# Transformer layer with bidirectional gated linear attention and product-key expert retrieval

A Trainium2 kernel in raw Bass, and a series of changes to it. Each change is traced through the code, then its result is given.

The kernel runs one layer in stages: modulation, projections, the decay factors of a two-direction gated linear attention, the attention, the output mix, retrieval scores with top-k, and two sweeps over the experts. Each stage opens a block with one instruction stream per engine: SP issues the main loads and stores, PE multiplies into PSUM, and ACT, the vector engine and gpsimd do the element work. In the large projections and the expert products the matrix operands are split into a high and a low `F32R` part and multiplied in three products. Buffers stand at hand-chosen offsets and are reused from stage to stage. Within a block the order between engines comes from counted semaphores, with drains or further waits between dependent instructions on one engine.

## The inputs

The reference program's inputs, by name, type and shape:

~~~text
x: float32 [1, 1024, 1024]
c: float32 [1, 1024]
w_mod: float32 [1, 1024, 6144]
b_mod: float32 [1, 6144]
g_pre_mix: float32 [1, 1024]
g_post_mix: float32 [1, 1024]
w_in: float32 [1, 1024, 2080]
w_alpha_f: float32 [1, 16, 256]
b_alpha_f: float32 [1, 256]
w_alpha_b: float32 [1, 16, 256]
b_alpha_b: float32 [1, 256]
g_gla_head: float32 [1, 512]
w_pool: float32 [1, 4, 128, 128]
pool_scale: float32 [1, 512]
w_out: float32 [1, 1024, 1024]
g_pre_ffn: float32 [1, 1024]
g_post_ffn: float32 [1, 1024]
w_peer_q: float32 [1, 1024, 2048]
peer_sub_keys: float32 [1, 8, 2, 128, 128]
peer_u: float32 [1, 16384, 1024]
peer_v: float32 [1, 16384, 1024]
~~~

## The kernel

This version passes the check below. Parts that the changes do not touch are left out, as marked.

~~~python
from contextlib import ExitStack
import numpy as np
import concourse.bass as bass
from concourse import mybir
F32 = mybir.dt.float32
F32R = mybir.dt.float32r
U32 = mybir.dt.uint32
ALU = mybir.AluOpType
ACT = mybir.ActivationFunctionType
AX = mybir.AxisListType.X
P = 128
D = 1024
S = 1024
KC = D // P
TT = S // P
HALF = 512
N_MOD = 6
EPS = 1e-6
GLA_HEADS, GLA_DK, GLA_DV = 4, 64, 128
PAIRS = GLA_HEADS // 2
CHUNK = 64
NCHUNK = S // CHUNK
TAU = 16.0
RANK = 16
WINDOWS = (2, 4, 8, 16)
PAD = WINDOWS[-1] // 2
HEADS, NKEYS, TOPK = 8, 128, 16
QTILES = 2 * HEADS
TOK = 16
GTOK = P // 2
BLOCK_STEPS = GTOK // TOK
STEPS = TT * HEADS
LOWEST = -3.0e38
VECS = [("b_mod", N_MOD * KC), ("g_pre_mix", KC), ("g_post_mix", KC), ("b_alpha_f", PAIRS),
        ("b_alpha_b", PAIRS), ("g_gla_head", GLA_HEADS), ("pool_scale", 4), ("g_pre_ffn", KC), ("g_post_ffn", KC)]
VCOL = {}
for _name, _n in VECS:
    VCOL[_name] = (sum(n for _, n in VCOL.values()), _n)
NVEC = sum(n for _, n in VECS)
MOD_TILES = N_MOD * KC
MOD_FIRST = 2 * KC
MOD_LOAD = 2
MOD_PER_PAIR = 5
QKRP = 12
def split_hi(act, hi, raw):
    return act.activation(hi, raw, ACT.Copy)
def split_lo(dve, lo, raw, hi):
    return dve.tensor_tensor(lo, raw, hi.bitcast(F32), ALU.subtract)
# ... lines 49 to 59 left out
def layer(nc, t_in, out):
    g = Layer(nc, t_in, out)
    with ExitStack() as ctx:
        def sem(name):
            return ctx.enter_context(nc.semaphore(name))
        def small(name, shape, dt=F32):
            return ctx.enter_context(nc.sbuf_tensor(name, shape, dt))
        g.sem = sem
        g.x1_d = nc.dram_tensor("x1_d", (TT, P, D), F32, kind="Internal").ap()
        g.s_d = nc.dram_tensor("s_d", (TT * HEADS, P, 2, NKEYS), F32, kind="Internal").ap()
        g.act_d = nc.dram_tensor("act_d", (NKEYS, P, S), F32, kind="Internal").ap()
        g.gate_d = nc.dram_tensor("gate_d", (S // GTOK, P, NKEYS, GTOK), F32, kind="Internal").ap()
# ... lines 72 to 94 left out
        with nc.psum_tensor("mix0", [P, D], F32) as mix0, nc.psum_tensor("mix1", [P, D], F32) as mix1:
# ... lines 96 to 124 left out
def modulation(g):
# ... lines 126 to 144 left out
    with nc.psum_tensor("tp_a0", [P, S], F32) as tp0, nc.psum_tensor("tp_a1", [P, S], F32) as tp1, nc.Block() as block:
        tp = [tp0, tp1]
        @block.sync
        def _(sp):
            sp.dma_start(g.silu_row[:], i["c"].to_broadcast([P, D])).then_inc(c_in, 16)
            for t in range(TT):
                sp.dma_start(x[:, t, :], i["x"][t * P:(t + 1) * P, :]).then_inc(x_in[t], 16)
            sp.dma_start(g.vecs[:], i["vecs"]).then_inc(vecs_in, 16)
            sp.dma_start(g.consts[:], i["consts"]).then_inc(consts_in, 16)
            for s in range(early // MOD_LOAD):
                tiles = slice(s * MOD_LOAD, (s + 1) * MOD_LOAD)
                sp.dma_start(w_mod[:, tiles, :], i["w_mod"][tiles].rearrange("n p d -> p n d")).then_inc(w_mod_in[s], 16)
            sp.wait_ge(cols_ready, 1)
            for n in range(2):
                sp.dma_start(g.w_raw[n][:], i["w_qkrp"][n]).then_inc(g.w_raw_in[n], 16)
        @block.scalar
        def _(act):
            act.wait_ge(c_in, 16)
            act.activation(g.silu_row[:], g.silu_row[:], ACT.Silu).then_inc(silu_ready, 1)
            for t in range(TT):
                act.wait_ge(x_in[t], 16)
                if t:
                    act.wait_ge(ssq_ready, t)
                act.activation(junk[:], x[:, t, :], ACT.Square, accum_out=g.ssq[:, t:t + 1]).then_inc(ssq_ready, 1)
            act.wait_ge(ssq_ready, TT)
            act.wait_ge(eps_ready, 1)
            act.activation(g.rstd[:, 0:TT], g.ssq[:, 0:TT], ACT.Sqrt, scale=1.0 / D, bias=g.eps[:]).then_inc(root_ready, 1)
            act.wait_ge(cols_ready, 1)
            modulate_transposed(g, "a", x, hf, tp, g.scale1, g.mod[:, 0:KC], sems, act, None, None)
            for n in range(2):
                act.wait_ge(g.w_raw_in[n], 16)
                split_hi(act, g.w_hi[n][:], g.w_raw[n][:]).then_inc(g.w_hi_ready, 1)
# ... lines 177 to 203 left out
        def _(pe):
            pe.wait_ge(consts_in, 16)
            pe.wait_ge(xn_ready, 1)
            modulate_transposed(g, "a", x, hf, tp, None, None, sems, None, None, pe)
def projections(g):
# ... lines 209 to 226 left out
    POOL_AT = {2: 0, 4: 1, 6: 2}
    ROWS_AT = {4: 0, 6: 1, 7: 2}
# ... lines 229 to 233 left out
    VP = KC * HALF // D
    LOADS = QKRP + 2 * 1 + VP
    with nc.psum_tensor("acc_b0", [P, S], F32) as acc0, nc.psum_tensor("acc_b1", [P, S], F32) as acc1, \
            nc.psum_tensor("rows", [P, HALF], F32) as rows, \
# ... lines 238 to 241 left out
        def _(sp):
            late = i["w_mod"].rearrange("n p d -> p n d")
            sp.dma_start(w_mod[:], late[:, early:early + MOD_PER_PAIR, :]).then_inc(w_mod_in, 16)
            with sp.Fori(1, QKRP // 2) as r:
                for s in range(2):
                    sp.wait_ge(lo_ready, (r - 1) * 2 + s + 1)
                    sp.dma_start(raw[s][:], i["w_qkrp"][r * 2 + s]).then_inc(raw_in[s], 16)
                sp.wait_ge(mod_done, r)
                sp.dma_start(w_mod[:], late[:, bass.ds(early + r * MOD_PER_PAIR, MOD_PER_PAIR), :]).then_inc(w_mod_in, 16)
            for n in range(QKRP, QKRP + 1 + VP):
                sp.wait_ge(lo_ready, n - 1)
                src = i["w_rank"] if n == QKRP else i["w_v"][n - QKRP - 1]
                sp.dma_start(raw[n % 2][:], src).then_inc(raw_in[n % 2], 16)
            sp.wait_ge(tile_done, QKRP)
            sp.dma_start(w_pool[:], i["w_pool"]).then_inc(pool_in, 16)
            sp.dma_start(edges[:], i["edges"]).then_inc(pool_in, 16)
# ... lines 258 to 405 left out
def decays(g):
# ... lines 407 to 412 left out
    e_inv = g.at("e_inv", 104, [P, PAIRS, S])
    e_end = g.at("e_end", 112, [P, PAIRS, S])
    g.q_dec = [g.at(f"q_dec{d}", (187, 144)[d], [P, PAIRS, S]) for d in range(2)]
    g.k_inv = [g.at(f"k_inv{d}", 128 + 24 * d, [P, PAIRS, S]) for d in range(2)]
    g.k_end = [g.at(f"k_end{d}", 136 + 24 * d, [P, PAIRS, S]) for d in range(2)]
    g.gamma = g.at("gamma", 168, [P, 2, PAIRS, NCHUNK])
    soft = [g.at(f"softplus{n}", 169 + 8 * n, [P, PAIRS, S]) for n in range(2)]
    w_alpha = g.at("w_alpha", 185, [P, GLA_HEADS * GLA_DK])
    consts_in, weights_in = sem("reset_in"), sem("small_w_in")
    logits, logit_out, ln_ready, scan_ready, tail_ready, exps_ready, k_end_done = (sem(n) for n in (
        "logits", "logit_out", "ln_ready", "scan_ready", "tail_ready", "exps_ready", "k_end_done"))
    with ExitStack() as banks:
        lps = [banks.enter_context(nc.psum_tensor(f"logit{n}", [P, S], F32)) for n in range(PAIRS)]
        block = banks.enter_context(nc.Block())
        flat = lambda a: a[:].rearrange("p a b -> p (a b)")
        chunks = lambda a, pair: a[:, pair, :].rearrange("p (n c) -> p n c", c=CHUNK)
        last_of = lambda a, pair: chunks(a, pair)[:, :, CHUNK - 1:CHUNK]
        @block.sync
        def _(sp):
            sp.dma_start(w_alpha[:], i["w_alpha"]).then_inc(weights_in, 16)
            sp.dma_start(reset[:], i["reset"]).then_inc(consts_in, 16)
        @block.tensor
        def _(pe):
            pe.wait_ge(weights_in, 16)
            for d in range(2):
                if d:
                    pe.wait_ge(logit_out, 1)
                rows = slice(64 * d, 64 * d + RANK)
                for pair in range(PAIRS):
                    for half in range(2):
                        cols = slice(half * HALF, (half + 1) * HALF)
                        last = pe.matmul(lps[pair][:, cols], w_alpha[rows, pair * P:(pair + 1) * P], g.za[rows, cols],
                                         start=True, stop=True)
                last.then_inc(logits, 1)
        @block.scalar
        def _(act):
            def softplus(d):
                act.wait_ge(logit_out, d + 1)
                if d:
                    act.wait_ge(scan_ready, d)
                act.activation(flat(soft[0]), flat(la), ACT.Abs)
                act.drain()
                act.activation(flat(soft[0]), flat(soft[0]), ACT.Exp, scale=-1.0)
                act.drain()
                act.activation(flat(soft[1]), flat(soft[0]), ACT.Ln, bias=1.0).then_inc(ln_ready, 1)
            softplus(0)
            for d in range(2):
                act.wait_ge(scan_ready, d + 1)
                for pair in range(PAIRS):
                    act.activation(g.gamma[:, d, pair, :], last_of(prefix, pair).squeeze(2), ACT.Exp, scale=1.0 / TAU)
                act.wait_ge(tail_ready, d + 1)
                b = prefix if d == 0 else e_end
                act.activation(flat(e_q), flat(b), ACT.Exp, scale=1.0 / TAU).then_inc(exps_ready, 1)
                act.activation(flat(e_inv), flat(b), ACT.Exp, scale=-1.0 / TAU).then_inc(exps_ready, 1)
                act.drain()
                if d == 0:
                    softplus(1)
                act.activation(flat(e_end), flat(tail), ACT.Exp, scale=1.0 / TAU).then_inc(exps_ready, 1)
        @block.gpsimd
        def _(pool):
            pool.wait_ge(exps_ready, 3)
            keys = g.z[:, 2:4, :].rearrange("p a b -> p (a b)")
            pool.tensor_tensor(flat(g.k_end[0]), keys, flat(e_end), ALU.mult).then_inc(k_end_done, 1)
        @block.vector
        def _(dve):
            def logit(d):
                bias = g.vec("b_alpha_f" if d == 0 else "b_alpha_b")
                dve.wait_ge(logits, d + 1)
                for pair in range(PAIRS):
                    last = dve.tensor_scalar(la[:, pair, :], lps[pair][:], bias[:, pair:pair + 1], None, ALU.add)
                last.then_inc(logit_out, 1)
            logit(0)
            dve.wait_ge(consts_in, 16)
            for d in range(2):
                dve.wait_ge(logit_out, d + 1)
                dve.wait_ge(ln_ready, d + 1)
                dve.scalar_tensor_tensor(flat(la), flat(la), 0.0, flat(soft[1]), ALU.min, ALU.subtract)
                dve.drain()
                for pair in range(PAIRS):
                    last = dve.tensor_tensor_scan(prefix[:, pair, :], reset[:], la[:, pair, :], 0.0, ALU.mult, ALU.add)
                last.then_inc(scan_ready, 1)
                dve.drain()
                for pair in range(PAIRS):
                    total = last_of(prefix, pair).to_broadcast([P, NCHUNK, CHUNK])
                    if d == 0:
                        last = dve.tensor_tensor(chunks(tail, pair), total, chunks(prefix, pair), ALU.subtract)
                    else:
                        dve.wait_ge(exps_ready, 3)
                        dve.tensor_tensor(tail[:, pair, :], prefix[:, pair, :], la[:, pair, :], ALU.subtract)
                        dve.wait_ge(k_end_done, 1)
                        dve.drain()
                        last = dve.tensor_tensor(chunks(e_end, pair), total, chunks(tail, pair), ALU.subtract)
                last.then_inc(tail_ready, 1)
                if d == 0:
                    logit(1)
                q, k = g.z[:, 0:2, :].rearrange("p a b -> p (a b)"), g.z[:, 2:4, :].rearrange("p a b -> p (a b)")
                dve.wait_ge(exps_ready, 3 * d + 1)
                dve.scalar_tensor_tensor(flat(g.q_dec[d]), q, GLA_DK ** -0.5, flat(e_q), ALU.mult, ALU.mult)
                dve.wait_ge(exps_ready, 3 * d + 2)
                dve.tensor_tensor(flat(g.k_inv[d]), k, flat(e_inv), ALU.mult)
                dve.drain()
            dve.wait_ge(exps_ready, 6)
            dve.tensor_tensor(flat(g.k_end[1]), k, flat(e_end), ALU.mult)
def attention(g):
    nc, i, sem = g.nc, g.i, g.sem
    g.o = g.at("o", 0, [P, TT, GLA_HEADS * GLA_DV])
    k_tok = [g.at(f"k_tok{d}", 68 + 8 * d, [P, TT, PAIRS * P]) for d in range(2)]
    state = g.at("state", 84, [P, 2, PAIRS, NCHUNK, GLA_DV])
    scores = [g.at(f"scores{n}", 169 + 0.5 * n, [P, P]) for n in range(4)]
    kt_ps, kt_out, upd_ps, upd_done, sc_ps, sc_out, o_ps_done, o_out = (sem(n) for n in (
        "kt_ps", "kt_out", "upd_ps", "upd_done", "sc_ps", "sc_out", "o_done", "o_out"))
    o_ssq, o_root, o_rstd = sem("o_ssq"), sem("o_root"), sem("o_rstd")
# ... lines 525 to 528 left out
    with ExitStack() as banks:
        bank = lambda name: banks.enter_context(nc.psum_tensor(name, [P, 4, P], F32))
# ... lines 531 to 538 left out
        def _(sp):
            for n in range(WO_RING):
                sp.dma_start(g.wo_raw[n][:], i["w_out"][:, MIX_ORDER[n], :]).then_inc(g.wo_in[n], 16)
        @block.tensor
        def _(pe):
# ... lines 544 to 551 left out
            for n in range(steps):
# ... lines 553 to 563 left out
                last.then_inc(upd_ps, 1)
            def score(n):
                t, head = n // GLA_HEADS, n % GLA_HEADS
                pair, keys = head // 2, slice(GLA_DK * (head % 2), GLA_DK * (head % 2 + 1))
                cols = slice(t * P, (t + 1) * P)
                if n >= 2:
                    pe.wait_ge(sc_out, n - 1)
                for d in range(2):
                    last = pe.matmul(sps[n % 2][:, d, :], g.k_inv[d][keys, pair, cols], g.q_dec[d][keys, pair, cols],
                                     start=True, stop=True)
                last.then_inc(sc_ps, 1)
# ... lines 575 to 629 left out
        def _(act):
            for t in range(TT):
                act.wait_ge(o_ps_done, t + 1)
                for head in range(GLA_HEADS):
                    n = t * GLA_HEADS + head
                    if n:
                        act.wait_ge(o_ssq, n)
                    act.activation(junk[:], ops[t % 2][head % 2][:, head // 2, :], ACT.Square,
                                   accum_out=g.ssq[:, n:n + 1]).then_inc(o_ssq, 1)
                act.wait_ge(o_ssq, (t + 1) * GLA_HEADS)
                cols = slice(t * GLA_HEADS, (t + 1) * GLA_HEADS)
                act.activation(g.rstd[:, cols], g.ssq[:, cols], ACT.Sqrt, scale=1.0 / GLA_DV, bias=g.eps[:]).then_inc(o_root, 1)
                act.wait_ge(o_rstd, t + 1)
                for head in range(GLA_HEADS):
                    n = t * GLA_HEADS + head
                    last = act.activation(g.o[:, t, head * GLA_DV:(head + 1) * GLA_DV], ops[t % 2][head % 2][:, head // 2, :],
                                          ACT.Copy, scale=g.rstd[:, n:n + 1])
                last.then_inc(o_out, 1)
MIX_ORDER = (4, 5, 6, 7, 0, 1, 2, 3)
WO_RING = 4
def mix_out(g):
# ... lines 651 to 669 left out
    with ExitStack() as banks:
        otp = [banks.enter_context(nc.psum_tensor(f"otp{n}", [P, KC, P], F32)) for n in range(2)]
# ... lines 672 to 675 left out
        def _(sp):
            for n in range(WO_RING, KC):
                sp.wait_ge(wo_lo_ready, n - WO_RING + 1)
                sp.dma_start(raw[n % WO_RING][:], i["w_out"][:, MIX_ORDER[n], :]).then_inc(wo_in[n % WO_RING], 16)
            sp.wait_ge(ot_ps, GLA_HEADS)
            for t in range(TT):
                if t >= 2:
                    sp.wait_ge(xn_done, t - 1)
                    sp.wait_ge(x1_stored[t % 2], 16 * (t // 2))
                sp.dma_start(xt[t % 2][:], i["x"][t * P:(t + 1) * P, :]).then_inc(xt_in[t % 2], 16)
                if t == 2:
                    sp.wait_ge(wo_lo_ready, KC)
                    for s in range(2):
                        sp.dma_start(g.wq_raw[s][:], i["w_q"][s]).then_inc(g.wq_in[s], 16)
                if t >= 1:
                    sp.wait_ge(x1_ready, t)
                    sp.dma_start(g.x1_d[t - 1], xt[(t - 1) % 2][:]).then_inc(x1_stored[(t - 1) % 2], 16)
            sp.wait_ge(x1_ready, TT)
            sp.dma_start(g.x1_d[TT - 1], xt[(TT - 1) % 2][:]).then_inc(x1_stored[(TT - 1) % 2], 16)
            for s in range(2):
                sp.wait_ge(x1_stored[s], 16 * TT // 2)
        @block.gpsimd
        def _(pool):
            for n in range(KC - GLA_HEADS):
                k = MIX_ORDER[n]
                pool.wait_ge(m_hi_ready, n + 1)
                split_lo(pool, m_lo[:, k, :], g.z[:, 4 + k, :], m_hi[:, k, :]).then_inc(pooled_lo, 1)
        @block.scalar
        def _(act):
            for n, k in enumerate(MIX_ORDER):
                act.wait_ge(wo_in[n % WO_RING], 16 * (n // WO_RING + 1))
                split_hi(act, wo_hi[:, k, :], raw[n % WO_RING][:]).then_inc(wo_hi_ready, 1)
                if k < GLA_HEADS:
                    act.wait_ge(mf_ready, k + 1)
                split_hi(act, m_hi[:, k, :], mf[k][:] if k < GLA_HEADS else g.z[:, 4 + k, :]).then_inc(m_hi_ready, 1)
            def modulate(t):
                act.wait_ge(xt_ps, t + 1)
# ... lines 713 to 720 left out
            for t in range(TT):
                act.wait_ge(mixed, t + 1)
                act.activation(junk[:], mps[t % 2][:], ACT.Square, accum_out=g.ssq[:, 2 * t:2 * t + 1]).then_inc(act_self, 1)
                act.wait_ge(act_self, 2 * t + 1)
                act.activation(g.rstd[:, 2 * t:2 * t + 1], g.ssq[:, 2 * t:2 * t + 1], ACT.Sqrt, scale=1.0 / D,
                               bias=g.eps[:]).then_inc(mix_root, 1)
                act.wait_ge(x1_ready, t + 1)
                act.activation(junk[:], xt[t % 2][:], ACT.Square, accum_out=g.ssq[:, 2 * t + 1:2 * t + 2]).then_inc(act_self, 1)
                act.wait_ge(act_self, 2 * t + 2)
                act.activation(g.rstd[:, 2 * t + 1:2 * t + 2], g.ssq[:, 2 * t + 1:2 * t + 2], ACT.Sqrt, scale=1.0 / D,
                               bias=g.eps[:]).then_inc(x1_root, 1)
                if t:
                    modulate(t - 1)
                if t in (3, 4):
                    split_query(g, act, t - 3)
            modulate(TT - 1)
        @block.vector
        def _(dve):
            def split_wo(n, k):
                dve.wait_ge(wo_hi_ready, n + 1)
                split_lo(dve, wo_lo[:, k, :], raw[n % WO_RING][:], wo_hi[:, k, :]).then_inc(wo_lo_ready, 1)
            for k in range(GLA_HEADS):
                split_wo(k, MIX_ORDER[k])
                dve.wait_ge(ot_ps, k + 1)
                dve.scalar_tensor_tensor(mf[k][:], flat(otp[k % 2]), g.vec("g_gla_head")[:, k:k + 1], g.z[:, 4 + k, :],
                                         ALU.mult, ALU.mult).then_inc(mf_ready, 1)
            for k in range(GLA_HEADS):
                n = MIX_ORDER.index(k)
                split_wo(n, k)
                dve.wait_ge(m_hi_ready, n + 1)
                split_lo(dve, m_lo[:, k, :], mf[k][:], m_hi[:, k, :]).then_inc(heads_lo, 1)
            def modulated(t):
                dve.wait_ge(a_hi_ready, t + 1)
                cols = slice(t * P, (t + 1) * P)
                split_lo(dve, g.a_lo[:, :, cols], hf[t % 2][:], g.a_hi[:, :, cols]).then_inc(a_ready, 1)
            for t in range(TT):
                dve.wait_ge(mix_root, t + 1)
                dve.reciprocal(g.rstd[:, 2 * t:2 * t + 1], g.rstd[:, 2 * t:2 * t + 1])
                dve.drain()
                dve.scalar_tensor_tensor(junk_v[:], mps[t % 2][:], g.rstd[:, 2 * t:2 * t + 1], g.gate_rows[:, 0, :],
# ... lines 761 to 777 left out
        def _(pe):
            for h in range(GLA_HEADS):
# ... lines 780 to 783 left out
                last.then_inc(ot_ps, 1)
            def part(t, k, first, final):
                cols = slice(t * P, (t + 1) * P)
                for m, w, start, stop in ((m_hi, wo_hi, first, False), (m_hi, wo_lo, False, False), (m_lo, wo_hi, False, final)):
# ... lines 788 to 791 left out
            def transpose_xn(t):
                pe.wait_ge(xn_done, t + 1)
                if t >= 2:
                    pe.wait_ge(hf_ready, t - 1)
                else:
                    pe.wait_ge(mf_ready, GLA_HEADS)
                for k in range(KC):
                    last = pe.transpose(otp[t % 2][:, k, :], xn[t % 2][:, k * P:(k + 1) * P], g.ident)
                last.then_inc(xt_ps, 1)
            order = [(n, t) for n in range(KC - 2) for t in range(2)] + [(n, t) for t in range(2) for n in (KC - 2, KC - 1)]
            for n, t in order:
                k = MIX_ORDER[n]
                if t == 0:
                    pe.wait_ge(wo_lo_ready, n + 1)
                    if k < GLA_HEADS:
                        pe.wait_ge(heads_lo, k + 1)
                    else:
                        pe.wait_ge(pooled_lo, n + 1)
                last = part(t, k, n == 0, n == KC - 1)
                if n == KC - 1:
                    last.then_inc(mixed, 1)
            for t in range(2, TT):
                pe.wait_ge(x1_ready, t - 1)
                for n, k in enumerate(MIX_ORDER):
                    last = part(t, k, n == 0, n == KC - 1)
                last.then_inc(mixed, 1)
                transpose_xn(t - 2)
            for n in range(2):
                transpose_xn(TT - 2 + n)
                pe.wait_ge(g.wq_lo_ready, n + 1)
# ... lines 822 to 833 left out
def split_query_lo(g, dve, s):
    dve.wait_ge(g.wq_hi_ready, s + 1)
    split_lo(dve, g.wq_lo[s][:], g.wq_raw[s][:], g.wq_hi[s][:]).then_inc(g.wq_lo_ready, 1)
def topk_buffers(g):
    g.s_work = g.at("s_work", 96, [P, 2, NKEYS])
# ... lines 839 to 853 left out
def topk_head(g, dve, h, topk_done):
# ... lines 855 to 890 left out
    dve.tensor_reduce(g.chosen[:, :, bass.ds(h, 1), :].rearrange("p a b c -> p a (b c)") if isinstance(h, int) else
                      g.chosen[:, :, bass.ds(h, 1), :], g.match[:], AX, ALU.add).then_inc(topk_done, 1)
def finish_topk(g, dve, n, shifted, exps, slots_ready):
    dve.drain()
    dve.tensor_tensor(g.gates[:], g.top_all[:], g.top_all[:, :, 0:1].to_broadcast([P, HEADS, TOPK]), ALU.subtract)\
# ... lines 896 to 901 left out
    dve.tensor_tensor(g.gates[:], g.gates[:], g.norm[:].unsqueeze(2).to_broadcast([P, HEADS, TOPK]), ALU.mult)\
       .then_inc(slots_ready, 1)
def retrieval_scores(g):
    nc, i, sem = g.nc, g.i, g.sem
    raw, w_hi, w_lo, raw_in, hi_ready, lo_ready = g.wq_raw, g.wq_hi, g.wq_lo, g.wq_in, g.wq_hi_ready, g.wq_lo_ready
    q = [g.at(f"q{s}", 4 * s, [P, S]) for s in range(2)]
    keys = g.at("keys", 8, [P, QTILES, NKEYS])
    stage = [g.at(f"stage{s}", 16 + 4 * s, [P, TT, NKEYS]) for s in range(2)]
    topk_buffers(g)
    keys_in = sem("keys_in")
    s_stored = g.s_stored = [sem(f"s_stored{s}") for s in range(2)]
    q_done, q_out, s_done, s_out, stage_free = (sem(n) for n in (
        "q_done", "q_out", "s_done", "s_out", "stage_free"))
    topk_done = g.topk_first = sem("topk_first")
    g.u_raw = [g.at(f"u_raw{s}", 24 + 4 * s, [P, D]) for s in range(2)]
    g.u_hi = [g.at(f"u_hi{s}", 104 + 4 * s, [P, D], F32R) for s in range(2)]
    g.u_lo = [g.at(f"u_lo{s}", 112 + 4 * s, [P, D], F32R) for s in range(2)]
    g.u_in = [sem(f"u_in{s}") for s in range(2)]
    g.u_hi_ready, g.u_lo_ready = sem("u_hi_r"), sem("u_lo_r")
    g.shifted, g.exps, g.slots_ready = sem("shifted"), sem("exps"), sem("slots_ready")
    s_view = g.s_d.rearrange("(t h) p m n -> p t h m n", h=HEADS)
    with ExitStack() as banks:
        acc = g.mps
        sps = [banks.enter_context(nc.psum_tensor(f"s_ps{n}", [P, TT, NKEYS], F32)) for n in range(2)]
        block = banks.enter_context(nc.Block())
        @block.sync
        def _(sp):
            sp.dma_start(keys[:], i["keys"]).then_inc(keys_in, 16)
            for s in range(2):
                sp.dma_start(g.u_raw[s][:], i["u"][s]).then_inc(g.u_in[s], 16)
            sp.sem_inc(stage_free, 2)
            def store(r):
                for s in range(2):
                    sp.wait_ge(s_out, 2 * r + s + 1)
                    sp.dma_start(s_view[:, :, bass.ds(r, 1), s, :], stage[s][:].unsqueeze(2)).then_inc(s_stored[s], 16)
                if not isinstance(r, int):
                    for s in range(2):
                        sp.wait_ge(s_stored[s], (r + 1) * 16)
                        sp.sem_inc(stage_free, 1)
            with sp.Fori(0, HEADS - 1) as r:
                for s in range(2):
                    sp.wait_ge(lo_ready, 2 * r + s + 1)
                    sp.dma_start(raw[s][:], i["w_q"][2 * (r + 1) + s]).then_inc(raw_in[s], 16)
                store(r)
            store(HEADS - 1)
        @block.scalar
        def _(act):
            def split(s, count):
                act.wait_ge(raw_in[s], count)
                split_hi(act, w_hi[s][:], raw[s][:]).then_inc(hi_ready, 1)
            def evacuate(n, s):
                act.wait_ge(q_done, n + 1)
                act.activation(q[s][:], acc[s][:], ACT.Copy).then_inc(q_out, 1)
            with act.Fori(0, HEADS - 1) as r:
                for s in range(2):
                    evacuate(2 * r + s, s)
                    split(s, (r + 2) * 16)
            evacuate(QTILES - 2, 0)
            for s in range(2):
                act.wait_ge(g.u_in[s], 16)
                split_hi(act, g.u_hi[s][:], g.u_raw[s][:]).then_inc(g.u_hi_ready, 1)
            evacuate(QTILES - 1, 1)
        @block.vector
        def _(dve):
            def split(n, s):
                dve.wait_ge(hi_ready, n + 1)
                split_lo(dve, w_lo[s][:], raw[s][:], w_hi[s][:]).then_inc(lo_ready, 1)
            def scores_out(n, s):
                dve.wait_ge(s_done, n + 1)
                dve.wait_ge(stage_free, n + 1)
                dve.tensor_copy(g.s_work[:, s, :], sps[s][:, 0, :])
                dve.tensor_copy(stage[s][:], sps[s][:]).then_inc(s_out, 1)
            with dve.Fori(0, HEADS - 1) as r:
                for s in range(2):
                    split(2 * (r + 1) + s, s)
                    scores_out(2 * r + s, s)
                dve.drain()
                topk_head(g, dve, r, topk_done)
            for s in range(2):
                dve.wait_ge(g.u_hi_ready, s + 1)
                split_lo(dve, g.u_lo[s][:], g.u_raw[s][:], g.u_hi[s][:]).then_inc(g.u_lo_ready, 1)
            for s in range(2):
                scores_out(QTILES - 2 + s, s)
        @block.tensor
        def _(pe):
            def product(n, s, halves=(0, 1)):
                pe.wait_ge(lo_ready, n + 1)
                tile_product(pe, acc[s], w_hi[s], w_lo[s], g.a_hi, g.a_lo, halves).then_inc(q_done, 1)
            def score(n, s):
                pe.wait_ge(q_out, n + 1)
                for t in range(TT):
                    last = pe.matmul(sps[s][:, t, :], q[s][:, t * P:(t + 1) * P], keys[:, bass.ds(n, 1), :],
                                     start=True, stop=True)
                last.then_inc(s_done, 1)
            for s in range(2):
                product(s, s, halves=(1,))
            pe.wait_ge(keys_in, 16)
            score(0, 0)
            product(2, 0)
            score(1, 1)
            with pe.Fori(1, HEADS - 1) as r:
                for s in range(2):
                    product(2 * r + s + 1, 1 - s)
                    score(2 * r + s, s)
            product(QTILES - 1, 1)
            score(QTILES - 2, 0)
            pe.wait_ge(s_out, QTILES - 2)
            score(QTILES - 1, 1)
ROUNDS = S // HALF
RT = TT // ROUNDS
RING = 4
GROUP = 4
UNROLL = 2 * GROUP
# ... lines 1015 to 1020 left out
def load_expert(g, sp, r, n, s):
    if s % GROUP == 0:
        per = HALF // GTOK
        gates = g.gate_d[r * per:(r + 1) * per, :, bass.ds(n, GROUP), :]
        sp.dma_start(g.gt[s // GROUP][:], gates.rearrange("j p n t -> p j n t")).then_inc(g.gt_in[s // GROUP], 16)
    sp.dma_start(g.act_in[s % RING][:], g.act_d[n][:, r * HALF:(r + 1) * HALF]).then_inc(g.act_in_sem[s % RING], 16)
    sp.dma_start(g.v_raw[s % RING][:], g.i["v"][n]).then_inc(g.v_in[s % RING], 16)
def expert_sweep_1(g):
# ... lines 1029 to 1043 left out
    BANKS = 4
    PER = TOK // 2 // BANKS
    BANK_ORDER = [*range(1, BANKS), 0]
    with ExitStack() as banks:
        acc = [banks.enter_context(nc.psum_tensor(f"acc_u{n}", [P, S], F32)) for n in range(2)]
        gps_all = banks.enter_context(nc.psum_tensor("gate_ps", [P, TOK // 2, 2, NKEYS], F32))
        gps = [gps_all[:, n * PER:(n + 1) * PER] for n in range(BANKS)]
        block = banks.enter_context(nc.Block())
        def gate_columns(h, half, u):
            first = (h - half * BLOCK_STEPS) * TOK + u * TOK // 2
            return gate_block[half][:, :, bass.ds(first, TOK // 2)].rearrange("p n t -> p t n")
        def run(eng, step, after_block=lambda j, half: None, peel=1, opening=False):
            def tile(j, topk, load_last, opening=0):
                if opening:
                    step(0, 0, 0, 0, topk, True, False, True)
# ... lines 1059 to 1067 left out
            with eng.Fori(1 if opening else 0, TT - peel) as j:
                tile(j, True, True)
            for j in range(TT - peel, TT):
                tile(j, j < TT - 1, j < TT - 1)
        @block.sync
        def _(sp):
            sp.sem_inc(gelu_free, 2)
            for s in range(2):
                sp.sem_inc(gate_stored[s], 16)
            for s in range(2):
                sp.wait_ge(g.s_stored[s], HEADS * 16)
            sp.wait_ge(g.topk_first, HEADS)
            sp.dma_start(g.s_work[:], g.s_d[HEADS]).then_inc(s_in, 16)
            def step(j, h, half, b, topk, more, switch, opening=False):
                if more:
                    for s in range(2):
                        sp.wait_ge(lo_ready, 2 * b + s + 1)
                        sp.dma_start(raw[s][:], i["u"][2 * (b + 1) + s]).then_inc(raw_in[s], 16)
                else:
                    sp.wait_ge(gate_stored[0], (TT + 1) * 16)
                    for n in range(RING):
                        load_expert(g, sp, 0, n, n)
                for s in range(2):
                    sp.wait_ge(gelu_done, 2 * b + s + 1)
                    sp.dma_start(g.act_d[2 * b + s], gelu[s][:]).then_inc(act_stored[s], 16)
                    if topk and s == 0 and not (switch and isinstance(j, int)):
                        sp.wait_ge(topk_done, b + 1)
                        sp.dma_start(g.s_work[:], g.s_d[b + HEADS + 1]).then_inc(s_in, 16)
                for s in range(2):
                    sp.wait_ge(act_stored[s], (b + 1) * 16)
                    sp.sem_inc(gelu_free, 1)
            def after_block(j, half):
                if not (isinstance(j, int) and j == TT - 1 and half):
                    sp.wait_ge(gate_out, 2 * (j * HEADS + (half + 1) * BLOCK_STEPS) + 1)
                    sp.dma_start(g.gate_d[2 * j + half], gate_block[half][:]).then_inc(gate_stored[half], 16)
            run(sp, step, after_block, peel=2)
        @block.gpsimd
        def _(pool):
            def step(j, h, half, b, topk, more, switch, opening=False):
                for u in range(2):
                    pool.wait_ge(eq_ready, 2 * b + u + 1)
                    for part in (1, 0):
                        gate = g.slots[:, 2 + part, bass.ds(h * TOK + u * TOK // 2, TOK // 2)]
                        last = pool.tensor_tensor(onehot_2[u][:, :, part, :], onehot_2[u][:, :, 0, :].bitcast(F32),
                                                  gate.unsqueeze(2).to_broadcast([P, TOK // 2, NKEYS]), ALU.mult)
                    last.then_inc(onehot_ready, 1)
            run(pool, step)
        @block.scalar
        def _(act):
            def split(s, count):
                act.wait_ge(raw_in[s], count)
                split_hi(act, w_hi[s][:], raw[s][:]).then_inc(hi_ready, 1)
            act.wait_ge(g.shifted, 1)
            act.activation(g.gates[:], g.gates[:], ACT.Exp).then_inc(g.exps, 1)
            def step(j, h, half, b, topk, more, switch, opening=False):
                for s in range(2):
                    act.wait_ge(tile_done, 2 * b + s + 1)
                    act.wait_ge(gelu_free, 2 * b + s + 1)
                    act.activation(gelu[s][:], acc[s][:], ACT.Gelu).then_inc(gelu_done, 1)
                    if s == 0:
                        act.wait_ge(gate_stored[half], (j + 1) * 16)
                    act.wait_ge(gate_ps, 2 * BANKS * (b + 1) + (s + 1) * BANKS)
                    act.activation(gate_columns(h, half, s), gps_all[:, :, 0, :], ACT.Copy).then_inc(high_out, 1)
                    if more:
                        split(s, (b + 2) * 16)
                    if switch and s == 0:
                        act.wait_ge(g.shifted, j + 2)
                        act.activation(g.gates[:], g.gates[:], ACT.Exp).then_inc(g.exps, 1)
            run(act, step)
        @block.vector
        def _(dve):
            def split(n, s):
                dve.wait_ge(hi_ready, n + 1)
                split_lo(dve, w_lo[s][:], raw[s][:], w_hi[s][:]).then_inc(lo_ready, 1)
            def take_slots(turn):
                dve.wait_ge(slots_ps, turn)
# ... lines 1144 to 1163 left out
            compare(0, 0, 0)
            def step(j, h, half, b, topk, more, switch, opening=False):
                def gates_out(u):
                    dve.wait_ge(high_out, 2 * b + u + 1)
                    dst = gate_columns(h, half, u)
                    dve.tensor_tensor(dst, dst, gps_all[:, :, 1, :], ALU.add).then_inc(gate_out, 1)
                compare(b, h * TOK, 1)
                if topk:
# ... lines 1172 to 1188 left out
        @block.tensor
        def _(pe):
            flat = lambda a: a.rearrange("p a b -> p (a b)")
            def transpose_slots():
                for n, src in enumerate((flat(g.chosen[:, 0]), flat(g.chosen[:, 1]), flat(g.gates[:]))):
                    last = pe.transpose(gps[0][:, n // 2, n % 2, :], src, g.ident)
                last.then_inc(slots_ps, 1)
            pe.sem_inc(gate_ps, 2 * BANKS)
            def step(j, h, half, b, topk, more, switch, opening=False):
                def product(s):
                    pe.wait_ge(lo_ready, 2 * b + s + 1)
                    tile_product(pe, acc[s], w_hi[s], w_lo[s], g.a_hi, g.a_lo).then_inc(tile_done, 1)
                def gates(s):
                    pe.wait_ge(gate_out, 2 * b + s + 1)
                    if switch and s:
                        pe.wait_ge(g.slots_ready, j + 2)
                        transpose_slots()
                    pe.wait_ge(onehot_ready, 2 * b + s + 1)
                    for n in BANK_ORDER:
                        if n == 0:
                            pe.wait_ge(slots_out, j + (2 if switch and s else 1))
                        for t in range(n * PER, (n + 1) * PER):
                            last = pe.matmul(gps[n][:, t % PER], onehot_1[s][:, t, :], onehot_2[s][:, t], start=True, stop=True)
                        last.then_inc(gate_ps, 1)
                product(0)
                if opening:
                    pe.wait_ge(gate_out, 1)
                    pe.wait_ge(g.slots_ready, 1)
                    transpose_slots()
                    product(1)
                    gates(0)
                else:
                    gates(0)
                    product(1)
                gates(1)
            run(pe, step, opening=True)
def expert_sweep_2(g):
    nc, i, sem = g.nc, g.i, g.sem
    N = NKEYS
    v_raw, gt, at, v_in, gt_in, at_in = g.v_raw, g.gt, g.act_in, g.v_in, g.gt_in, g.act_in_sem
    v_hi = [g.at(f"v_hi{s}", 4 * s, [P, D], F32R) for s in range(2)]
    v_lo = [g.at(f"v_lo{s}", 8 + 4 * s, [P, D], F32R) for s in range(2)]
    c_lo = [g.at(f"c_lo{s}", 16 + 2 * s, [P, HALF], F32R) for s in range(2)]
    junk = g.at("junk_y", 20, [P, D])
# ... lines 1233 to 1241 left out
    with ExitStack() as banks:
        yps = [banks.enter_context(nc.psum_tensor(f"y_ps{n}", [P, D], F32)) for n in range(RT)]
        block = banks.enter_context(nc.Block())
        @block.sync
        def _(sp):
            def refill(r, n, s):
                m = r * N + n
                sp.wait_ge(cf_r, m - RING + 1)
                sp.wait_ge(vlo_r, m - RING + 1)
                load_expert(g, sp, r, n, s)
            for n in range(RING, UNROLL):
                sp.wait_ge(vlo_r, n - RING + 1)
                load_expert(g, sp, 0, n, n)
            sp.dma_start(g.gate_d[S // GTOK - 1], gate_block[:]).then_inc(g.gate_stored[1], 16)
            for r in range(ROUNDS):
                for part in range(2):
                    with sp.Fori(part * N // UNROLL // 2 if r or part else 1, (part + 1) * N // UNROLL // 2) as q:
                        for s in range(UNROLL):
                            refill(r, UNROLL * q + s, s)
                    if r == 0 and part == 0:
                        sp.dma_start(x1[:], g.x1_d.rearrange("t p d -> p t d")).then_inc(x1_in, 16)
                if r == 0:
                    sp.wait_ge(g.gate_stored[1], (TT + 1) * 16)
# ... lines 1265 to 1267 left out
        @block.gpsimd
        def _(pool):
            pool.wait_ge(x1_in, 16)
            for r in range(ROUNDS):
                for t in range(RT):
                    pool.wait_ge(y_scaled, r * RT + t + 1)
                    pool.tensor_tensor(y[:, t, :], y[:, t, :], x1[:, r * RT + t, :], ALU.add).then_inc(out_ready, 1)
                    store(pool, r, t)
            pool.wait_ge(out_stored, TT * 16)
        @block.scalar
        def _(act):
# ... lines 1279 to 1342 left out
            def product(r, n, s, first=False, last=False):
                m = r * N + n
                pe.wait_ge(vlo_r, m + 1)
                pe.wait_ge(clo_r, m + 1)
                for t in range(RT):
                    if first and r:
                        pe.wait_ge(y_ssq, (r - 1) * RT + t + 1)
                    ch, cl = c_hi[s][:, t * P:(t + 1) * P], c_lo[s][:, t * P:(t + 1) * P]
                    for k, (c, v) in enumerate(((ch, v_hi), (ch, v_lo), (cl, v_hi))):
                        for half in range(2):
                            cols = slice(half * HALF, (half + 1) * HALF)
                            done = pe.matmul(yps[t][:, cols], c, v[s][:, cols], start=first and k == 0, stop=last and k == 2)
                    if last:
                        done.then_inc(tile_summed, 1)
                if last:
                    pe.wait_ge(tile_summed, (r + 1) * RT)
                    pe.sem_inc(used, 1)
                else:
                    done.then_inc(used, 1)
# ... lines 1362 to 1408 left out
def kernel(**inputs):
# ... lines 1410 to 1413 left out
    t_in = {n[3:]: nc.dram_tensor(n, a.shape, F32, kind="ExternalInput").ap() for n, a in arrays.items()}
    out = nc.dram_tensor("out", (S, D), F32, kind="ExternalOutput").ap()
# ... lines 1416 to 1419 left out
~~~

## The check

Each version is built for the chip and then run in the instruction-level simulator with its race detector on. The run must end, and the outputs must be finite and agree with the reference within bounds. A version can fail by a data race (a PSUM bank conflict among them), a semaphore race, a deadlock, NaN or inf, wrong values, a read of memory that it has not written, or a refusal by the build. The simulator fills memory that was never written with NaN and refuses most reads of bytes that still belong to an earlier tile.

## Change 1, to the kernel above

~~~diff
--- before.py
+++ after.py
@@ -993,13 +993,9 @@
                     last = pe.matmul(sps[s][:, t, :], q[s][:, t * P:(t + 1) * P], keys[:, bass.ds(n, 1), :],
                                      start=True, stop=True)
                 last.then_inc(s_done, 1)
-            for s in range(2):
-                product(s, s, halves=(1,))
+            product(0, 0)
             pe.wait_ge(keys_in, 16)
-            score(0, 0)
-            product(2, 0)
-            score(1, 1)
-            with pe.Fori(1, HEADS - 1) as r:
+            with pe.Fori(0, HEADS - 1) as r:
                 for s in range(2):
                     product(2 * r + s + 1, 1 - s)
                     score(2 * r + s, s)
@@ -1074,8 +1070,6 @@
             sp.sem_inc(gelu_free, 2)
             for s in range(2):
                 sp.sem_inc(gate_stored[s], 16)
-            for s in range(2):
-                sp.wait_ge(g.s_stored[s], HEADS * 16)
             sp.wait_ge(g.topk_first, HEADS)
             sp.dma_start(g.s_work[:], g.s_d[HEADS]).then_inc(s_in, 16)
             def step(j, h, half, b, topk, more, switch, opening=False):
@@ -1195,11 +1189,13 @@
                 last.then_inc(slots_ps, 1)
             pe.sem_inc(gate_ps, 2 * BANKS)
             def step(j, h, half, b, topk, more, switch, opening=False):
-                def product(s):
+                for s in range(2):
                     pe.wait_ge(lo_ready, 2 * b + s + 1)
                     tile_product(pe, acc[s], w_hi[s], w_lo[s], g.a_hi, g.a_lo).then_inc(tile_done, 1)
-                def gates(s):
                     pe.wait_ge(gate_out, 2 * b + s + 1)
+                    if opening and s == 0:
+                        pe.wait_ge(g.slots_ready, 1)
+                        transpose_slots()
                     if switch and s:
                         pe.wait_ge(g.slots_ready, j + 2)
                         transpose_slots()
@@ -1210,17 +1206,6 @@
                         for t in range(n * PER, (n + 1) * PER):
                             last = pe.matmul(gps[n][:, t % PER], onehot_1[s][:, t, :], onehot_2[s][:, t], start=True, stop=True)
                         last.then_inc(gate_ps, 1)
-                product(0)
-                if opening:
-                    pe.wait_ge(gate_out, 1)
-                    pe.wait_ge(g.slots_ready, 1)
-                    transpose_slots()
-                    product(1)
-                    gates(0)
-                else:
-                    gates(0)
-                    product(1)
-                gates(1)
             run(pe, step, opening=True)
 def expert_sweep_2(g):
     nc, i, sem = g.nc, g.i, g.sem
~~~

The change makes retrieval_scores compute its first products whole, the first one ahead of an unpeeled loop, drops the s_stored wait in expert_sweep_1, and gives that sweep's tensor step one plain order. Two things are to be checked: whether product(0, 0) and the loop from r=0 leave acc complete before each evacuation, and whether the last store from stage lands before s_d is read or stage's bytes are reused.

`product` is now called only with `halves=(0, 1)`, the form the kernel already uses to overwrite `acc` for tiles 2 to 15. The calls number 1 + 14 + 1 = 16, in order of n on `acc[n % 2]`, one `q_done` each. `evacuate` waits for `q_done` n + 1. Product n follows `score(n - 2)`, which waited for `q_out` n - 1, so the older tile has left.

`store(HEADS - 1)` writes head 7. The deleted wait held back SP's later work. SP's next DMA reads `s_d[8]`, head 0, stored and awaited in the loop, into `s_work` at 96; `stage` is at 16 to 24. `s_d[15]` is read at b = 6, behind step 0's wait on `act_stored`. That store covers 128 partitions, hence 16 engines, and the Trainium skill, "DMA: Bandwidth & Descriptors", states that an increment lands after every earlier write of its engine. Any completed 16-engine SP load issued after the head 7 stores orders the same.

In the sweep's opening step, ACT asks for `tile_done` 2 only after `gate_ps` 12, preset 8 plus the first 4, so the plain order closes no circle.

Verdict: it passes the check.

Result: the version passed the check.

## Change 2, on top of change 1

~~~diff
--- before.py
+++ after.py
@@ -465,14 +465,15 @@
                 act.activation(flat(e_q), flat(b), ACT.Exp, scale=1.0 / TAU).then_inc(exps_ready, 1)
                 act.activation(flat(e_inv), flat(b), ACT.Exp, scale=-1.0 / TAU).then_inc(exps_ready, 1)
                 act.drain()
+                act.activation(flat(e_end), flat(tail), ACT.Exp, scale=1.0 / TAU).then_inc(exps_ready, 1)
                 if d == 0:
                     softplus(1)
-                act.activation(flat(e_end), flat(tail), ACT.Exp, scale=1.0 / TAU).then_inc(exps_ready, 1)
         @block.gpsimd
         def _(pool):
-            pool.wait_ge(exps_ready, 3)
-            keys = g.z[:, 2:4, :].rearrange("p a b -> p (a b)")
-            pool.tensor_tensor(flat(g.k_end[0]), keys, flat(e_end), ALU.mult).then_inc(k_end_done, 1)
+            for d in range(2):
+                k = g.z[:, 2:4, :].rearrange("p a b -> p (a b)")
+                pool.wait_ge(exps_ready, 3 * d + 3)
+                pool.tensor_tensor(flat(g.k_end[d]), k, flat(e_end), ALU.mult).then_inc(k_end_done, 1)
         @block.vector
         def _(dve):
             def logit(d):
@@ -497,7 +498,6 @@
                     if d == 0:
                         last = dve.tensor_tensor(chunks(tail, pair), total, chunks(prefix, pair), ALU.subtract)
                     else:
-                        dve.wait_ge(exps_ready, 3)
                         dve.tensor_tensor(tail[:, pair, :], prefix[:, pair, :], la[:, pair, :], ALU.subtract)
                         dve.wait_ge(k_end_done, 1)
                         dve.drain()
@@ -511,8 +511,6 @@
                 dve.wait_ge(exps_ready, 3 * d + 2)
                 dve.tensor_tensor(flat(g.k_inv[d]), k, flat(e_inv), ALU.mult)
                 dve.drain()
-            dve.wait_ge(exps_ready, 6)
-            dve.tensor_tensor(flat(g.k_end[1]), k, flat(e_end), ALU.mult)
 def attention(g):
     nc, i, sem = g.nc, g.i, g.sem
     g.o = g.at("o", 0, [P, TT, GLA_HEADS * GLA_DV])
@@ -736,19 +734,16 @@
             modulate(TT - 1)
         @block.vector
         def _(dve):
-            def split_wo(n, k):
-                dve.wait_ge(wo_hi_ready, n + 1)
-                split_lo(dve, wo_lo[:, k, :], raw[n % WO_RING][:], wo_hi[:, k, :]).then_inc(wo_lo_ready, 1)
             for k in range(GLA_HEADS):
-                split_wo(k, MIX_ORDER[k])
                 dve.wait_ge(ot_ps, k + 1)
                 dve.scalar_tensor_tensor(mf[k][:], flat(otp[k % 2]), g.vec("g_gla_head")[:, k:k + 1], g.z[:, 4 + k, :],
                                          ALU.mult, ALU.mult).then_inc(mf_ready, 1)
-            for k in range(GLA_HEADS):
-                n = MIX_ORDER.index(k)
-                split_wo(n, k)
-                dve.wait_ge(m_hi_ready, n + 1)
-                split_lo(dve, m_lo[:, k, :], mf[k][:], m_hi[:, k, :]).then_inc(heads_lo, 1)
+            for n, k in enumerate(MIX_ORDER):
+                dve.wait_ge(wo_hi_ready, n + 1)
+                split_lo(dve, wo_lo[:, k, :], raw[n % WO_RING][:], wo_hi[:, k, :]).then_inc(wo_lo_ready, 1)
+                if k < GLA_HEADS:
+                    dve.wait_ge(m_hi_ready, n + 1)
+                    split_lo(dve, m_lo[:, k, :], mf[k][:], m_hi[:, k, :]).then_inc(heads_lo, 1)
             def modulated(t):
                 dve.wait_ge(a_hi_ready, t + 1)
                 cols = slice(t * P, (t + 1) * P)
@@ -798,18 +793,16 @@
                 for k in range(KC):
                     last = pe.transpose(otp[t % 2][:, k, :], xn[t % 2][:, k * P:(k + 1) * P], g.ident)
                 last.then_inc(xt_ps, 1)
-            order = [(n, t) for n in range(KC - 2) for t in range(2)] + [(n, t) for t in range(2) for n in (KC - 2, KC - 1)]
-            for n, t in order:
-                k = MIX_ORDER[n]
-                if t == 0:
-                    pe.wait_ge(wo_lo_ready, n + 1)
-                    if k < GLA_HEADS:
-                        pe.wait_ge(heads_lo, k + 1)
-                    else:
-                        pe.wait_ge(pooled_lo, n + 1)
-                last = part(t, k, n == 0, n == KC - 1)
-                if n == KC - 1:
-                    last.then_inc(mixed, 1)
+            for n, k in enumerate(MIX_ORDER):
+                pe.wait_ge(wo_lo_ready, n + 1)
+                if k < GLA_HEADS:
+                    pe.wait_ge(heads_lo, k + 1)
+                else:
+                    pe.wait_ge(pooled_lo, n + 1)
+                for t in range(2):
+                    last = part(t, k, n == 0, n == KC - 1)
+                    if n == KC - 1:
+                        last.then_inc(mixed, 1)
             for t in range(2, TT):
                 pe.wait_ge(x1_ready, t - 1)
                 for n, k in enumerate(MIX_ORDER):
@@ -909,7 +902,7 @@
     stage = [g.at(f"stage{s}", 16 + 4 * s, [P, TT, NKEYS]) for s in range(2)]
     topk_buffers(g)
     keys_in = sem("keys_in")
-    s_stored = g.s_stored = [sem(f"s_stored{s}") for s in range(2)]
+    s_stored = [sem(f"s_stored{s}") for s in range(2)]
     q_done, q_out, s_done, s_out, stage_free = (sem(n) for n in (
         "q_done", "q_out", "s_done", "s_out", "stage_free"))
     topk_done = g.topk_first = sem("topk_first")
@@ -934,10 +927,9 @@
                 for s in range(2):
                     sp.wait_ge(s_out, 2 * r + s + 1)
                     sp.dma_start(s_view[:, :, bass.ds(r, 1), s, :], stage[s][:].unsqueeze(2)).then_inc(s_stored[s], 16)
-                if not isinstance(r, int):
-                    for s in range(2):
-                        sp.wait_ge(s_stored[s], (r + 1) * 16)
-                        sp.sem_inc(stage_free, 1)
+                for s in range(2):
+                    sp.wait_ge(s_stored[s], (r + 1) * 16)
+                    sp.sem_inc(stage_free, 1)
             with sp.Fori(0, HEADS - 1) as r:
                 for s in range(2):
                     sp.wait_ge(lo_ready, 2 * r + s + 1)
@@ -993,9 +985,13 @@
                     last = pe.matmul(sps[s][:, t, :], q[s][:, t * P:(t + 1) * P], keys[:, bass.ds(n, 1), :],
                                      start=True, stop=True)
                 last.then_inc(s_done, 1)
-            product(0, 0)
+            for s in range(2):
+                product(s, s, halves=(1,))
             pe.wait_ge(keys_in, 16)
-            with pe.Fori(0, HEADS - 1) as r:
+            score(0, 0)
+            product(2, 0)
+            score(1, 1)
+            with pe.Fori(1, HEADS - 1) as r:
                 for s in range(2):
                     product(2 * r + s + 1, 1 - s)
                     score(2 * r + s, s)
~~~

The change puts both k_end products on gpsimd and e_end ahead of softplus(1), regroups mix_out's vector and tensor loops, restores the peeled retrieval start, and waits for every store. Two things are to be checked: whether ACT's direction 0 read of tail finishes before direction 1 writes tail, and whether mix_out's waits on mf_ready, wo_lo_ready and heads_lo form no cycle.

ACT's direction 0 read of `tail` is the `e_end` exponential, now issued before `softplus(1)`. Two `act.drain()` lines lie between it and the `Ln` that gives `ln_ready` 2, and a drain waits for the engine to be idle (the Trainium skill, "PSUM — Partial Sum Buffer"). The vector engine writes `tail` in direction 1 behind `dve.wait_ge(ln_ready, d + 1)`, value 2, so the read is over. `dve.wait_ge(k_end_done, 1)` likewise puts gpsimd's read of `e_end` before its rewrite.

In mix_out the first vector loop waits only for `ot_ps` 1 to 4 and raises `mf_ready` to 4. The low parts for n = 0 to 3 need `wo_hi_ready` 1 to 4; there k is 4 to 7, so ACT skips its `mf_ready` wait. They let SP refill the ring. For n = 4 to 7 ACT finds `mf_ready` met and gives `m_hi_ready` 5 to 8, from which `heads_lo` 1 to 4 follow. PE takes these in order of n, so no cycle forms.

The final `store` waits for 8 × 16 = 128 per semaphore before the sweep reads `s_d`.

Verdict: it passes the check.

Result: the version passed the check.

## Change 3, on top of change 2

~~~diff
--- before.py
+++ after.py
@@ -465,15 +465,14 @@
                 act.activation(flat(e_q), flat(b), ACT.Exp, scale=1.0 / TAU).then_inc(exps_ready, 1)
                 act.activation(flat(e_inv), flat(b), ACT.Exp, scale=-1.0 / TAU).then_inc(exps_ready, 1)
                 act.drain()
-                act.activation(flat(e_end), flat(tail), ACT.Exp, scale=1.0 / TAU).then_inc(exps_ready, 1)
                 if d == 0:
                     softplus(1)
+                act.activation(flat(e_end), flat(tail), ACT.Exp, scale=1.0 / TAU).then_inc(exps_ready, 1)
         @block.gpsimd
         def _(pool):
-            for d in range(2):
-                k = g.z[:, 2:4, :].rearrange("p a b -> p (a b)")
-                pool.wait_ge(exps_ready, 3 * d + 3)
-                pool.tensor_tensor(flat(g.k_end[d]), k, flat(e_end), ALU.mult).then_inc(k_end_done, 1)
+            pool.wait_ge(exps_ready, 3)
+            keys = g.z[:, 2:4, :].rearrange("p a b -> p (a b)")
+            pool.tensor_tensor(flat(g.k_end[0]), keys, flat(e_end), ALU.mult).then_inc(k_end_done, 1)
         @block.vector
         def _(dve):
             def logit(d):
@@ -498,6 +497,7 @@
                     if d == 0:
                         last = dve.tensor_tensor(chunks(tail, pair), total, chunks(prefix, pair), ALU.subtract)
                     else:
+                        dve.wait_ge(exps_ready, 3)
                         dve.tensor_tensor(tail[:, pair, :], prefix[:, pair, :], la[:, pair, :], ALU.subtract)
                         dve.wait_ge(k_end_done, 1)
                         dve.drain()
@@ -511,6 +511,8 @@
                 dve.wait_ge(exps_ready, 3 * d + 2)
                 dve.tensor_tensor(flat(g.k_inv[d]), k, flat(e_inv), ALU.mult)
                 dve.drain()
+            dve.wait_ge(exps_ready, 6)
+            dve.tensor_tensor(flat(g.k_end[1]), k, flat(e_end), ALU.mult)
 def attention(g):
     nc, i, sem = g.nc, g.i, g.sem
     g.o = g.at("o", 0, [P, TT, GLA_HEADS * GLA_DV])
~~~

In decays, the change puts e_end after softplus(1), leaves gpsimd only k_end[0], moves k_end[1] to the vector engine, and adds an exps_ready wait before direction 1 writes tail. Two things are to be checked: whether softplus(1) and the exps_ready wait never block each other, and whether direction 0's reads of tail and e_end finish before direction 1 overwrites them.

`softplus(1)` asks for `logit_out` 2 and `scan_ready` 1. The vector engine gives `scan_ready` 1 after its first scan and `logit_out` 2 in `logit(1)`, both before it waits for any `exps_ready`. ACT can therefore finish the `Ln`, giving `ln_ready` 2, and go on to the `e_end` exponential, giving `exps_ready` 3, with no further semaphore wait. The vector engine reaches `dve.wait_ge(exps_ready, 3)` after `ln_ready` 2, its own scan and `scan_ready` 2. Neither engine holds back what the other needs.

`tail` is read in direction 0 by that `e_end` exponential, whose completion is increment 3. Direction 1 writes `tail` directly behind the wait for 3. `e_end` is read by gpsimd's `k_end[0]` product, which gives `k_end_done` 1, and `dve.wait_ge(k_end_done, 1)` stands before the vector engine's write of `e_end`. ACT's own rewrite of `e_end` comes behind `tail_ready` 2, later still. It gives `exps_ready` 6, the count for which the vector engine's `k_end[1]` product waits.

Verdict: it passes the check.

Result: the version passed the check.

## Change 4, on top of change 2

~~~diff
--- before.py
+++ after.py
@@ -465,15 +465,14 @@
                 act.activation(flat(e_q), flat(b), ACT.Exp, scale=1.0 / TAU).then_inc(exps_ready, 1)
                 act.activation(flat(e_inv), flat(b), ACT.Exp, scale=-1.0 / TAU).then_inc(exps_ready, 1)
                 act.drain()
-                act.activation(flat(e_end), flat(tail), ACT.Exp, scale=1.0 / TAU).then_inc(exps_ready, 1)
                 if d == 0:
                     softplus(1)
+                act.activation(flat(e_end), flat(tail), ACT.Exp, scale=1.0 / TAU).then_inc(exps_ready, 1)
         @block.gpsimd
         def _(pool):
-            for d in range(2):
-                k = g.z[:, 2:4, :].rearrange("p a b -> p (a b)")
-                pool.wait_ge(exps_ready, 3 * d + 3)
-                pool.tensor_tensor(flat(g.k_end[d]), k, flat(e_end), ALU.mult).then_inc(k_end_done, 1)
+            pool.wait_ge(exps_ready, 3)
+            keys = g.z[:, 2:4, :].rearrange("p a b -> p (a b)")
+            pool.tensor_tensor(flat(g.k_end[0]), keys, flat(e_end), ALU.mult).then_inc(k_end_done, 1)
         @block.vector
         def _(dve):
             def logit(d):
@@ -510,7 +509,8 @@
                 dve.scalar_tensor_tensor(flat(g.q_dec[d]), q, GLA_DK ** -0.5, flat(e_q), ALU.mult, ALU.mult)
                 dve.wait_ge(exps_ready, 3 * d + 2)
                 dve.tensor_tensor(flat(g.k_inv[d]), k, flat(e_inv), ALU.mult)
-                dve.drain()
+            dve.wait_ge(exps_ready, 6)
+            dve.tensor_tensor(flat(g.k_end[1]), k, flat(e_end), ALU.mult)
 def attention(g):
     nc, i, sem = g.nc, g.i, g.sem
     g.o = g.at("o", 0, [P, TT, GLA_HEADS * GLA_DV])
~~~

In decays, the change puts e_end after softplus(1), leaves gpsimd only k_end[0], moves k_end[1] to the vector engine after the loop, and removes the drain ending each direction. Two things are to be checked: whether ACT's direction 0 read of tail finishes before direction 1 writes tail, and whether e_q and e_inv are fully read before ACT rewrites them.

ACT now runs `softplus(1)`, whose `Ln` gives `ln_ready` 2, and only then issues `act.activation(flat(e_end), flat(tail), ...)`, which gives `exps_ready` 3. On the vector engine the last waits before direction 1's first write of `tail` are `exps_ready` 1 and 2 in direction 0, then `logit_out` 2 and `ln_ready` 2. `logit_out` 2 is the vector engine's own increment, and the others are met by ACT work that precedes the exponential. After `ln_ready` 2 the vector engine rewrites `la`, scans, drains its own queue and writes `tail[:, 0, :]`. The line `dve.wait_ge(k_end_done, 1)`, which does follow `exps_ready` 3, stands behind that write. It covers pair 1, but pair 0 has no order against ACT's read.

`e_q` and `e_inv` are read by the `q_dec[0]` and `k_inv[0]` products. ACT rewrites them behind `tail_ready` 2, and direction 1 has drains after the `la` update and after the scans before that increment. The removed drain therefore exposes neither buffer. The unordered write of `tail` can replace pair 0's values while `e_end` is being computed from them.

Verdict: it fails with a data race.

Result: the version failed with a data race.

~~~text
RaceCondition: Single-core race (core 0)
WRITE(tail_1067) without proper synchronization with prior op READ(tail_1067) which is Activation instruction #72, but this WRITE is only synchronized with Activation instructions through #71.
Prior Instruction I-1120 : ACT Activation out=[dt.float32@e_end_1070_set:[[2048, 128], [1, 2048]]] in=[dt.float32@tail_1067_set:[[2048, 128], [1, 2048]], 0, 0.0625, 0] func=ActivationFunctionType.Exp  update:S[exps_ready]++1
Current Instruction I-1162 : DVE TensorTensor out=[dt.float32@tail_1067_set:[[2048, 128], [1, 1024]]] in=[dt.float32@prefix_1066_set:[[2048, 128], [1, 1024]], dt.float32@la_1065_set:[[2048, 128], [1, 1024]]] op=AluOpType.subtract 
~~~
